# A change to a kernel

A Trainium2 kernel in Tile for eight cores. Each change is traced through the code before it is run; then its result is given, and at the end why.

## The reference

~~~python
import math
import jax, jax.numpy as jnp
from jax import lax
import numpy as np
D_MODEL = 1024
BATCH = 1
SEQ = 1024
DEPTH = 1
CHUNK = 64
N_META = 16
N_SB_HEADS = 8
SB_HEAD_DIM = 64
SB_WIDTH = N_SB_HEADS * SB_HEAD_DIM
CONV_CHANNELS = 512
CONV_KERNEL = 31
MIX_WIDTH = SB_WIDTH + CONV_CHANNELS
IN_COLS = 3 * SB_WIDTH + 2 * CONV_CHANNELS
D_FF = ((8 * D_MODEL // 3 + 255) // 256) * 256
QUERY_BLOCK = 128
EPS = 1e-6
kernel_name = "hybrid_stickbreak_conformer_conv_block"
def _rmsnorm(x, g):
    xf = x.astype(jnp.float32)
    y = xf * lax.rsqrt(jnp.mean(xf * xf, axis=-1, keepdims=True) + EPS)
    return (y * g.astype(jnp.float32)).astype(x.dtype)
def _layernorm(x, g, b):
    xf = x.astype(jnp.float32)
    mu = jnp.mean(xf, axis=-1, keepdims=True)
    var = jnp.mean(jnp.square(xf - mu), axis=-1, keepdims=True)
    y = (xf - mu) * lax.rsqrt(var + EPS)
    return (y * g.astype(jnp.float32) + b.astype(jnp.float32)).astype(x.dtype)
def _stick_breaking_attention(q, k, v):
    b, l, h, dh = q.shape
    n_blocks = -(-l // QUERY_BLOCK)
    lp = n_blocks * QUERY_BLOCK
    pad = [(0, 0), (0, lp - l), (0, 0), (0, 0)]
    q = jnp.pad(q, pad)
    k = jnp.pad(k, pad)
    v = jnp.pad(v, pad)
    scale = 1.0 / math.sqrt(dh)
    q_blocks = q.reshape(b, n_blocks, QUERY_BLOCK, h, dh).transpose(1, 0, 2, 3, 4)
    starts = jnp.arange(n_blocks, dtype=jnp.int32) * QUERY_BLOCK
    key_pos = jnp.arange(lp, dtype=jnp.int32)
    def one_block(args):
        qi, start = args
        z = jnp.einsum('bqhd,bkhd->bhqk', qi, k).astype(jnp.float32) * scale
        t = start + jnp.arange(QUERY_BLOCK, dtype=jnp.int32)
        mask = key_pos[None, :] < t[:, None]
        log_beta = jax.nn.log_sigmoid(z)
        log_1m_beta = jnp.where(mask, jax.nn.log_sigmoid(-z), 0.0)
        rev = lax.cumsum(log_1m_beta, axis=3, reverse=True)
        excl = jnp.concatenate([rev[..., 1:], jnp.zeros_like(rev[..., :1])], axis=-1)
        w = jnp.where(mask, jnp.exp(log_beta + excl), 0.0)
        return jnp.einsum('bhqk,bkhd->bqhd', w.astype(v.dtype), v)
    out = lax.map(one_block, (q_blocks, starts))
    out = out.transpose(1, 0, 2, 3, 4).reshape(b, lp, h, dh)
    return out[:, :l]
def _conformer_conv(a, gate, dw_w, dw_b, ln_g, ln_b):
    u = a * jax.nn.sigmoid(gate)
    c = u.shape[-1]
    u = lax.conv_general_dilated(
        u, dw_w.astype(u.dtype)[:, None, :], window_strides=(1,),
        padding=[(CONV_KERNEL - 1, 0)],
        dimension_numbers=('NWC', 'WIO', 'NWC'), feature_group_count=c)
    u = u + dw_b.astype(u.dtype)
    u = _layernorm(u, ln_g, ln_b)
    return jax.nn.silu(u)
def setup_float32(seed: int = 0) -> dict:
    key = jax.random.key(0)
    ks = jax.random.split(key, 16)
    f32 = jnp.float32
    nrm = lambda k, shape, s: jax.random.normal(k, shape, f32) * s
    return {
        "x": jax.random.normal(ks[0], (BATCH, SEQ, D_MODEL), f32),
        "meta_tokens": nrm(ks[1], (N_META, D_MODEL), 1.0),
        "mix_norm_g": 1.0 + nrm(ks[2], (DEPTH, D_MODEL), 0.02),
        "w_in": nrm(ks[3], (DEPTH, D_MODEL, IN_COLS), D_MODEL ** -0.5),
        "conv_dw_w": nrm(ks[4], (DEPTH, CONV_KERNEL, CONV_CHANNELS), CONV_KERNEL ** -0.5),
        "conv_dw_b": nrm(ks[5], (DEPTH, CONV_CHANNELS), 0.02),
        "conv_ln_g": 1.0 + nrm(ks[6], (DEPTH, CONV_CHANNELS), 0.02),
        "conv_ln_b": nrm(ks[7], (DEPTH, CONV_CHANNELS), 0.02),
        "w_out": nrm(ks[8], (DEPTH, MIX_WIDTH, D_MODEL), MIX_WIDTH ** -0.5),
        "ffn_norm_g": 1.0 + nrm(ks[9], (DEPTH, D_MODEL), 0.02),
        "w_gate": nrm(ks[10], (DEPTH, D_MODEL, D_FF), D_MODEL ** -0.5),
        "w_up": nrm(ks[11], (DEPTH, D_MODEL, D_FF), D_MODEL ** -0.5),
        "w_down": nrm(ks[12], (DEPTH, D_FF, D_MODEL), D_FF ** -0.5),
        "final_norm_g": 1.0 + nrm(ks[13], (D_MODEL,), 0.02),
    }
def reference_float32(x, meta_tokens, mix_norm_g, w_in, conv_dw_w, conv_dw_b, conv_ln_g, conv_ln_b,
              w_out, ffn_norm_g, w_gate, w_up, w_down, final_norm_g):
    b = x.shape[0]
    meta = jnp.broadcast_to(meta_tokens.astype(x.dtype)[None], (b, N_META, D_MODEL))
    h = jnp.concatenate([meta, x], axis=1)
    l = h.shape[1]
    for i in range(DEPTH):
        hn = _rmsnorm(h, mix_norm_g[i])
        proj = jnp.einsum('bld,dc->blc', hn, w_in[i])
        q, k, v, ca, cg = jnp.split(
            proj, [SB_WIDTH, 2 * SB_WIDTH, 3 * SB_WIDTH, 3 * SB_WIDTH + CONV_CHANNELS], axis=-1)
        heads = lambda t: t.reshape(b, l, N_SB_HEADS, SB_HEAD_DIM)
        attn = _stick_breaking_attention(heads(q), heads(k), heads(v)).reshape(b, l, SB_WIDTH)
        conv = _conformer_conv(ca, cg, conv_dw_w[i], conv_dw_b[i], conv_ln_g[i], conv_ln_b[i])
        mixed = jnp.concatenate([attn, conv], axis=-1)
        h = h + jnp.einsum('blc,cd->bld', mixed, w_out[i])
        hn = _rmsnorm(h, ffn_norm_g[i])
        g = jnp.einsum('bld,df->blf', hn, w_gate[i])
        u = jnp.einsum('bld,df->blf', hn, w_up[i])
        h = h + jnp.einsum('blf,fd->bld', jax.nn.silu(g) * u, w_down[i])
    h = _rmsnorm(h, final_norm_g)
    return h[:, N_META:]
_drawn_inputs = setup_float32
def setup_float32(seed=0):
    import zlib
    import numpy as np
    out = dict(_drawn_inputs(seed))
    spreads = {}
    factors = {'mix_norm_g': 4.137,
     'conv_dw_b': 3.813,
     'conv_ln_g': 15.863,
     'conv_ln_b': 36.056,
     'ffn_norm_g': 4.37,
     'final_norm_g': 20.543}
    for name, (base, spread) in spreads.items():
        noise = np.random.default_rng([zlib.crc32(name.encode()), seed]).standard_normal(out[name].shape)
        drawn = base * np.exp(spread * noise) if base else spread * noise
        out[name] = __import__('jax').numpy.asarray(drawn.astype(out[name].dtype))
    for name, factor in factors.items():
        out[name] = (out[name] * factor).astype(out[name].dtype)
    return out
def setup_inputs():
    return {k: jnp.asarray(v).astype(jnp.bfloat16) for k, v in setup_float32(0).items()}
def reference(**inputs):
    out = reference_float32(**{k: v.astype(jnp.float32) for k, v in inputs.items()})
    return jax.tree.map(lambda v: v.astype(jnp.bfloat16), out)
~~~

## The kernel

This version passes the check below.

~~~python
import concourse.bass as bass
import concourse.tile as tile
from concourse import mybir
from concourse.kernels.custom_comms.mesh import tile_mesh_alltoall_device
from concourse.libnrt import PhysicalAddress, get_dma_mask_from_physical
from concourse.replica_groups import logical_to_physical_core_id
BF = mybir.dt.bfloat16
F32 = mybir.dt.float32
AF = mybir.ActivationFunctionType
OP = mybir.AluOpType
GROUPS = [list(range(8))]
EPS = 1e-6
D = 1024
KT = 8
NT = 1040
FF = 2816
NEG = -1.0e30
def input_shard_spec():
    ax = ("core_a", "core_b", "hbm")
    return {
        "x": (None, ax, None),
        "conv_dw_w": (None, None, ax),
        "conv_dw_b": (None, ax),
    }
def kernel(tc, ins, outs):
    nc = tc.nc
    out = outs[0]
    x = ins["x"][0]
    meta = ins["meta_tokens"]
    SZ = 190 * 1024
    with tc.sbuf_pool(name="s", bufs=1) as sp, tc.psum_pool(name="ps", bufs=1) as psum:
        WG, WU, WD, WO = 0, 45056, 90112, 135168
        R2 = WO + 16384
        class Region:
            def __init__(self, base, end):
                self.at, self.end = base, end
            def size(self, shape, dt):
                n = 1
                for k in shape[1:]:
                    n *= k
                n *= 4 if dt == F32 else 2
                return -(-n // 32) * 32
            def tile(self, shape, dt, name):
                n = self.size(shape, dt)
                t = sp.tile(shape, dt, name=name, offset=self.at, bufs=1)
                self.at += n
                assert self.at <= self.end, (name, self.at)
                return t
            def later(self, shape, dt, name):
                at = self.at
                self.at += self.size(shape, dt)
                assert self.at <= self.end, (name, self.at)
                return lambda: sp.tile(shape, dt, name=name, offset=at, bufs=1)
            def ring(self, shape, dt, name, bufs):
                n = self.size(shape, dt)
                base = self.at
                self.at += n * bufs
                assert self.at <= self.end, (name, self.at)
                cnt = [0]
                def get():
                    i = cnt[0]
                    cnt[0] += 1
                    return sp.tile(shape, dt, name=f"{name}_{i}", offset=base + (i % bufs) * n)
                return get
        C = Region(R2, SZ)
        xown = C.tile([128, D], BF, "xown")
        ident = C.tile([128, 128], BF, "ident")
        ones = C.tile([128, 128], BF, "ones")
        mhalf = C.tile([128, 1], F32, "mhalf")
        scr = C.tile([128, 2], F32, "scr")
        gfb = C.tile([128, 8], BF, "gfb")
        gf = C.tile([128, 8], F32, "gf")
        lng = C.tile([128, 4], BF, "lng")
        lnb = C.tile([128, 4], BF, "lnb")
        lngf = C.tile([128, 4], F32, "lngf")
        lnbf = C.tile([128, 4], F32, "lnbf")
        gm = C.tile([128, KT], BF, "gm")
        glb = C.tile([128, D], BF, "glb")
        apk = C.tile([128, 4, 128], BF, "apk")
        cmx = C.tile([128, 4, 128], BF, "cmx")
        R3 = C.at
        B = Region(R3, SZ)
        A = Region(WD, WD + 45056)
        hm = [B.tile([128, 2, 128], BF, f"hm{i}") for i in range(4)]
        hall = [B.tile([128, 8, 2, 128], BF, f"hall{i}") for i in range(4)]
        win = B.tile([128, KT, 5, 64], BF, "win")
        MT = B.at
        mt = B.tile([16, D], BF, "mt")
        mxs = B.tile([16, D], BF, "mxs")
        f32ring = B.ring([128, 512], F32, "f32", 4)
        print("proj end", B.at, SZ, flush=True)
        junk = sp.tile([128, D], BF, name="junk", offset=WD + 36000)
        xs = sp.tile([128, D], BF, name="xs", offset=WD + 38048)
        qT = A.tile([128, D], BF, "qT")
        kT = A.tile([128, D], BF, "kT")
        kmt = A.tile([128, 240], BF, "kmt")
        onesp = A.tile([128, 240], BF, "onesp")
        identp = A.tile([128, 240], BF, "identp")
        tri = A.tile([128, 128], BF, "tri")
        tri16 = A.tile([128, 128], BF, "tri16")
        hmeta = A.tile([128, KT, 16], BF, "hmeta")
        nones = A.tile([128, 128], BF, "nones")
        mask = A.tile([128, 128], BF, "mask")
        vsb = A.tile([128, 8, 64], BF, "vsb")
        vm = A.tile([128, 8, 64], BF, "vm")
        vmeta = A.tile([128, 64], BF, "vmeta")
        mgs = A.tile([128, 16], F32, "mgs")
        mtg = A.tile([64, 16], F32, "mtg")
        U = A.tile([128, 15 + NT // 2], BF, "U")
        sw = A.tile([128, 16, 2, 64], BF, "sw")
        i2 = A.tile([128, 64], BF, "i2")
        dw = A.tile([31, 2, 64], BF, "dw")
        w2 = A.tile([128, 32], BF, "w2")
        dwb = A.tile([128, 1], BF, "dwb")
        dwbf = A.tile([128, 1], F32, "dwbf")
        sm = A.tile([128, 8], F32, "sm")
        sm2 = A.tile([128, 8], F32, "sm2")
        st6 = A.tile([128, 6], F32, "st6")
        mv = A.tile([128, 4], F32, "mv")
        apay = A.tile([128, 8, 64], BF, "apay")
        arecv = A.tile([128, 8, 64], BF, "arecv")
        cn = A.tile([128, 512], BF, "cn")
        make_SP = A.later([128, 4736], BF, "SP")
        make_LB = A.later([128, 4736], BF, "LB")
        make_C = A.later([128, 3840], BF, "C")
        print("att end", A.at, WD + 45056, flush=True)
        wo = sp.tile([128, KT, D], BF, name="wo", offset=WO)
        wg = sp.tile([128, KT, FF], BF, name="wg", offset=WG)
        wu = sp.tile([128, KT, FF], BF, name="wu", offset=WU)
        chunks = [(i * 512, min(512, FF - i * 512)) for i in range(6)]
        ET = mybir.EngineType
        region = tc.manual_schedule()
        region.__enter__()
        if True:
            uses = {}
            def bank(name, shape, dt, *banks):
                k = uses.get(banks, 0)
                uses[banks] = k + 1
                return psum.tile(shape, dt, name=f"{name}_{banks[0]}_{k}", offset=2048 * banks[k % len(banks)])
            qk = [bank("qk", [128, 512], F32, g) for g in range(2)]
            ccp = [bank("cc", [128, 512], F32, 2 + g) for g in range(2)]
            def rstd(dst, tmp, src, n):
                nc.gpsimd.tensor_scalar(tmp, src, EPS, None, op0=OP.add)
                nc.gpsimd.tensor_tensor(out=dst, in0=tmp, in1=mhalf[:n], op=OP.pow)
            wos = ins["w_out"][0].rearrange("(kt p) n -> p kt n", p=128)
            wgs = ins["w_gate"][0].rearrange("(kt p) n -> p kt n", p=128)
            wus = ins["w_up"][0].rearrange("(kt p) n -> p kt n", p=128)
            wlist = []
            for kt in (4, 5, 6, 7, 0, 1, 2, 3):
                wlist.append((wo[:, kt], wos[:, kt], wo[:, kt, 0:1]))
            for (o, n) in chunks:
                for dst, src in ((wg, wgs), (wu, wus)):
                    step = 4 if n < 512 else 1 if o < 1536 else 2
                    for k in range(0, KT, step):
                        wlist.append((dst[:, k : k + step, o : o + n], src[:, k : k + step, o : o + n], dst[:, k, o : o + 1]))
            wpos = [0]
            def weights(upto):
                for d, s, _ in wlist[wpos[0] : upto]:
                    nc.sync.dma_start(out=d, in_=s)
                wpos[0] = max(wpos[0], upto)
            def hold(src, copy):
                g = wlist[wpos[0]][2]
                copy(g[0 : src.shape[0]], src)
            with tc.collective(replica_groups=GROUPS, shared_outs=[h[:] for h in hall], sems=4) as cc:
                nc.sync.dma_start(out=xown[:], in_=x[:, :])
                nc.scalar.dma_start(out=mt[:], in_=meta[:, :])
                nc.scalar.dma_start(out=gm[:], in_=ins["mix_norm_g"][0].rearrange("(kt p) -> p kt", p=128), allow_slow_non_contiguous=True)
                pid = nc.sync.partition_id()
                win_src = ins["w_in"][0].rearrange("(kt p) (f e) -> p kt f e", p=128, f=5)
                def load_win(f):
                    nc.sync.dma_start(out=win[:, :, f], in_=win_src[:, :, f, bass.ds(pid * 64, 64)])
                for f in (0, 1, 3, 4):
                    load_win(f)
                nc.vector.memset(apay[:], 0.0)
                nc.vector.memset(scr[:], 0.0)
                nc.vector.memset(mhalf[:], -0.5)
                nc.vector.memset(ones[:], 1.0)
                nc.vector.memset(nones[:], -1.0)
                nc.vector.memset(mask[:], 0.0)
                nc.vector.memset(w2[:], 0.0)
                nc.vector.memset(U[:, 0:15], 0.0)
                nc.vector.memset(qT[64:128], 0.0)
                nc.vector.memset(kT[64:128], 0.0)
                nc.vector.memset(vmeta[:], 0.0)
                nc.vector.memset(kmt[:], 0.0)
                nc.vector.memset(identp[:], 0.0)
                nc.vector.memset(onesp[:], 0.0)
                nc.vector.memset(onesp[:, 112:128], -1.0)
                nc.scalar.activation(scr[:, 1:2], scr[:, 0:1], AF.Softplus)
                nc.gpsimd.memset(ident[:], 1.0)
                nc.gpsimd.affine_select(ident[:], ident[:], pattern=[[1, 128]], compare_op=OP.is_equal, fill=0.0, base=0, channel_multiplier=-1)
                for k in range(2):
                    nc.gpsimd.dma_start(out=dw[:, k], in_=ins["conv_dw_w"][0])
                dwb_src = ins["conv_dw_b"][0].rearrange("(c o) -> c o", o=1)
                nc.gpsimd.dma_start(out=dwb[0:64], in_=dwb_src, allow_slow_non_contiguous=True)
                nc.scalar.activation(junk[:, 0:576], xown[:, 0:576], AF.Square, scale=1.0 / 32.0, accum_out=sm[:, 0:1])
                nc.vector.scalar_tensor_tensor(junk[:, 576:1024], in0=xown[:, 576:1024], scalar=1.0 / 1024.0, in1=xown[:, 576:1024], op0=OP.mult, op1=OP.mult, accum_out=sm[:, 3:4])
                nc.vector.scalar_tensor_tensor(sm[:, 1:2], in0=sm[:, 0:1], scalar=EPS, in1=sm[:, 3:4], op0=OP.add, op1=OP.add)
                nc.gpsimd.tensor_tensor(out=sm[:, 2:3], in0=sm[:, 1:2], in1=mhalf[:], op=OP.pow)
                nc.scalar.activation(mxs[:], mt[:], AF.Square, scale=1.0 / 32.0, accum_out=sm2[:16, 0:1])
                warm = bank("warm", [128, 512], F32, 4)
                def warmup(n):
                    for _ in range(n):
                        nc.tensor.matmul(warm[:], lhsT=apay[:, 0:2].rearrange("p a b -> p (a b)"), rhs=apay[:].rearrange("p a b -> p (a b)"), start=True, stop=True)
                warmup(9)
                for q in range(4):
                    s = slice(q * 256, q * 256 + 256)
                    nc.vector.tensor_scalar(xs[:, s], xown[:, s], sm[:, 2:3], None, op0=OP.mult)
                for q in range(4):
                    hp = bank("hp", [128, 2, 128], BF, 6, 7)
                    for k in range(2):
                        kt = q * 2 + k
                        nc.tensor.transpose(hp[:, k], xs[:, kt * 128 : (kt + 1) * 128], ident[:])
                    (nc.vector.tensor_copy if q % 2 == 0 else nc.scalar.copy)(hm[q][:], hp[:])
                if True:
                    for q in range(4):
                        cc.remote_dma_broadcast_einops(hall[q][:].rearrange("p r k t -> p r (k t)"), hm[q][:].rearrange("p k t -> p (k t)"), remote_sem=cc.sems[q], repeat="R p f -> S p R f")
                    nc.vector.tensor_copy(win[:, 0, 2, 0:1], hm[3][:, 0, 0:1])
                    load_win(2)
                    nc.sync.dma_start(out=dwb[64:128], in_=dwb_src, allow_slow_non_contiguous=True)
                    nc.sync.dma_start(out=lng[:], in_=ins["conv_ln_g"][0].rearrange("(j p) -> p j", p=128), allow_slow_non_contiguous=True)
                    nc.sync.dma_start(out=lnb[:], in_=ins["conv_ln_b"][0].rearrange("(j p) -> p j", p=128), allow_slow_non_contiguous=True)
                    nc.sync.dma_start(out=gfb[:], in_=ins["ffn_norm_g"][0].rearrange("(kt p) -> p kt", p=128), allow_slow_non_contiguous=True)
                    weights(32)
                    warmup(8)
                    rstd(sm2[:16, 2:3], sm2[:16, 1:2], sm2[:16, 0:1], 16)
                    for f in (0, 1):
                        nc.vector.tensor_tensor(out=win[:, :, f], in0=win[:, :, f], in1=gm[:].unsqueeze(2).broadcast_to([128, KT, 64]), op=OP.mult)
                    nc.vector.tensor_scalar(mxs[:], mt[:], sm2[:16, 2:3], None, op0=OP.mult)
                    mp = bank("mp", [128, KT, 16], BF, 5)
                    for kt in range(KT):
                        nc.tensor.transpose(mp[:, kt], mxs[:, kt * 128 : (kt + 1) * 128], ident[:16, :16])
                    wt = bank("wt", [128, 32], BF, 4)
                    nc.tensor.transpose(wt[:, 0:31], dw[:].rearrange("j a c -> j (a c)"), ident[0:31, 0:31])
                    warm = bank("warm", [128, 512], F32, 7)
                    warmup(5)
                    nc.vector.tensor_copy(hmeta[:], mp[:])
                    nc.vector.tensor_copy(i2[0:64], ident[0:64, 0:64])
                    nc.vector.tensor_copy(i2[64:128], ident[64:128, 64:128])
                    nc.vector.tensor_copy(identp[:, 112:128], ident[:, 0:16])
                    nc.vector.tensor_scalar(w2[0:64, 1:32], wt[0:64, 0:31], 0.5, None, op0=OP.mult)
                    nc.vector.tensor_scalar(w2[64:128, 0:31], wt[64:128, 0:31], 0.5, None, op0=OP.mult)
                    for f in (3, 4, 2):
                        nc.vector.tensor_tensor(out=win[:, :, f], in0=win[:, :, f], in1=gm[:].unsqueeze(2).broadcast_to([128, KT, 64]), op=OP.mult)
                    nc.gpsimd.affine_select(mask[:], mask[:], pattern=[[1, 128]], compare_op=OP.is_gt, fill=NEG, base=0, channel_multiplier=-1)
                    nc.gpsimd.memset(tri[:], -1.0)
                    nc.gpsimd.affine_select(tri[:], tri[:], pattern=[[-1, 128]], compare_op=OP.is_gt, fill=0.0, base=0, channel_multiplier=1)
                    t16 = tri16[:].rearrange("p (b k) -> p b k", k=16)
                    nc.gpsimd.affine_select(t16, tri[:].rearrange("p (b k) -> p b k", k=16), pattern=[[16, 8], [0, 16]], compare_op=OP.is_ge, fill=0.0, base=15, channel_multiplier=-1)
                    for p2 in range(2):
                        st = 1 - p2
                        w2v = w2[:].rearrange("p (d two) -> p d two", two=2)[:, :, st : st + 1]
                        nc.gpsimd.tensor_tensor(
                            out=sw[:, :, p2, :],
                            in0=i2[:].unsqueeze(1).broadcast_to([128, 16, 64]),
                            in1=w2v.broadcast_to([128, 16, 64]),
                            op=OP.mult,
                        )
                    for q in range(4):
                        cc.wait_inc(cc.sems[q], 16, acquire=[hall[q][:]])
            def hseg(kt, g):
                return hall[kt // 2][:, 4 * g : 4 * g + 4, kt % 2, :]
            def htile(kt, r):
                return hall[kt // 2][:, r, kt % 2, :]
            def wcol(kt, f):
                return win[:, kt, f : f + 2].rearrange("p a b -> p (a b)")
            def mm(out_, kt, f, rhs):
                nc.tensor.matmul(out_, lhsT=wcol(kt, f), rhs=rhs, start=kt == 0, stop=kt == KT - 1)
            def gate(g, a, t, n, s0):
                nc.scalar.activation(t, g, AF.Tanh, scale=0.5)
                def mul():
                    for p in range(2):
                        nc.vector.scalar_tensor_tensor(
                            U[p * 64 : (p + 1) * 64, 15 + s0 : 15 + s0 + n // 2],
                            in0=t.rearrange("c (s two) -> c s two", two=2)[:, :, p],
                            scalar=1.0,
                            in1=a.rearrange("c (s two) -> c s two", two=2)[:, :, p],
                            op0=OP.add,
                            op1=OP.mult,
                        )
                return mul
            mq = bank("mq", [128, 3, 64], F32, 5)
            for kt in range(KT):
                mm(mq[:, 0, 0:16], kt, 0, hmeta[:, kt])
            for kt in range(KT):
                nc.tensor.matmul(mq[:16, 1, :], lhsT=hmeta[:, kt], rhs=win[:, kt, 2], start=kt == 0, stop=kt == KT - 1)
            for kt in range(KT):
                mm(mq[:, 2, 0:16], kt, 3, hmeta[:, kt])
            nc.vector.tensor_copy(kmt[0:64, 112:128], mq[64:128, 0, 0:16])
            nc.vector.tensor_copy(vmeta[:16], mq[:16, 1, :])
            nc.vector.tensor_copy(mgs[:], mq[:, 2, 0:16])
            def project_conv(g, lo, hi):
                for kt in range(lo, hi):
                    mm(ccp[g][:], kt, 3, hseg(kt, g))
            def project_qk(lo, hi):
                for g in (1, 0):
                    for kt in range(lo, hi):
                        mm(qk[g][:], kt, 0, hseg(kt, g))
            for q in range(4):
                project_qk(2 * q, 2 * q + 2)
                if q < 2:
                    for g in range(2):
                        project_conv(g, 2 * q, 2 * q + 2)
            vp = bank("vp", [128, 8, 64], F32, 7)
            def project_v(r):
                for kt in range(KT):
                    nc.tensor.matmul(vp[:, r], lhsT=htile(kt, r), rhs=win[:, kt, 2], start=kt == 0, stop=kt == KT - 1)
            vmp = bank("vmp", [128, 8, 64], F32, 6)
            for i in range(8):
                nc.tensor.matmul(vmp[:, i], lhsT=identp[:, 112 - 16 * i : 240 - 16 * i], rhs=vmeta[:], start=True, stop=True)
            for g in (1, 0):
                nc.vector.tensor_copy(kT[0:64, g * 512 : g * 512 + 512], qk[g][64:128])
                nc.scalar.copy(qT[0:64, g * 512 : g * 512 + 512], qk[g][0:64])
            nc.vector.tensor_copy(vm[:], vmp[:])
            cpay = sp.tile([64, 8, 128], BF, name="cpay", offset=MT)
            crecv = sp.tile([64, 8, 128], BF, name="crecv", offset=MT + 2048)
            SP, LB, CC = make_SP(), make_LB(), make_C()
            groups = [[(1, 7), (1, 5)], [(1, 6), (0, 2)], [(1, 4)], [(1, 3)], [(1, 2)], [(1, 1)], [(1, 0)], [(0, 3), (0, 1)], [(0, 0)], ["meta"]]
            where = {}
            for b, members in enumerate(groups):
                o = 0
                for m in members:
                    if m == "meta":
                        n = 128
                    else:
                        h, j = m
                        n = 128 * (4 * h + 4 - max(j, 4 * h))
                    where[m] = (b, o, n)
                    o += n
            def piece(t, m):
                b, o, n = where[m]
                return t[:, b * 512 + o : b * 512 + o + n]
            def width(b):
                return sum(where[m][2] for m in groups[b])
            later = {}
            at = 0
            for h in (1, 0):
                top = 4 * h + 3
                later[h, top] = piece(SP, (h, top))
                for j in reversed(range(top)):
                    n = where[h, j][2]
                    later[h, j] = CC[:, at : at + n] if (h, j) != (0, 0) else cn[:]
                    at += n
            def scores(b):
                z = bank("z", [128, 512], F32, 4, 5, 6)
                ops = []
                for m in groups[b]:
                    _, o, n = where[m]
                    if m == "meta":
                        for i in range(8):
                            ops.append((z[:, 0:128], kmt[:, 112 - 16 * i : 240 - 16 * i], qT[:, 128 * i : 128 * i + 128]))
                    else:
                        h, j = m
                        q0 = 128 * max(j, 4 * h)
                        ops.append((z[:, o : o + n], kT[:, 128 * j : 128 * j + 128], qT[:, q0 : q0 + n]))
                        if j >= 4 * h:
                            ops.append((z[:, o : o + 128], ident[:], mask[:]))
                for k, (d, l, r) in enumerate(ops):
                    nc.tensor.matmul(d, lhsT=l, rhs=r, start=k == 0, stop=k == len(ops) - 1)
                w = width(b)
                s32 = f32ring()
                nc.scalar.activation(s32[:, :w], z[:, :w], AF.Softplus, scale=0.125)
                nc.gpsimd.tensor_copy(SP[:, 512 * b : 512 * b + w], s32[:, :w])
                nc.vector.scalar_tensor_tensor(LB[:, 512 * b : 512 * b + w], in0=z[:, :w], scalar=0.125, in1=s32[:, :w], op0=OP.mult, op1=OP.subtract)
            def add_later(h, j):
                n, n1 = where[h, j][2], where[h, j + 1][2]
                s = piece(SP, (h, j))
                d = later[h, j]
                if n > n1:
                    nc.vector.tensor_copy(d[:, 0 : n - n1], s[:, 0 : n - n1])
                nc.vector.tensor_tensor(out=d[:, n - n1 : n], in0=s[:, n - n1 : n], in1=later[h, j + 1], op=OP.add)
            def weigh(b):
                p = bank("p", [128, 512], F32, 0, 1, 5, 6, 4)
                ops = []
                for m in groups[b]:
                    _, o, n = where[m]
                    d = p[:, o : o + n]
                    ops.append((d, tri16[:] if m == "meta" else tri[:], piece(SP, m)))
                    ops.append((d, ident[:], piece(LB, m)))
                    if m == "meta":
                        for i in range(8):
                            ops.append((d, onesp[:, 112 - 16 * i : 240 - 16 * i], later[i // 4, 0][:, 128 * (i % 4) : 128 * (i % 4) + 128]))
                    elif (m[0], m[1] + 1) in later:
                        s = later[m[0], m[1] + 1]
                        n1 = where[m[0], m[1] + 1][2]
                        ops.append((p[:, o + n - n1 : o + n], nones[:], s))
                for k, (d, l, r) in enumerate(ops):
                    nc.tensor.matmul(d, lhsT=l, rhs=r, start=k == 0, stop=k == len(ops) - 1)
                w = width(b)
                nc.scalar.activation(LB[:, 512 * b : 512 * b + w], p[:, :w], AF.Exp)
            def values(av, i):
                h = i // 4
                for j in range(i + 1):
                    c = 128 * (i - max(j, 4 * h))
                    nc.tensor.matmul(av[:, i], lhsT=piece(LB, (h, j))[:, c : c + 128], rhs=vsb[:, j], start=j == 0, stop=False)
                nc.tensor.matmul(av[:, i], lhsT=piece(LB, "meta"), rhs=vm[:, i], start=False, stop=True)
            def conv(cv, lo, hi):
                for d in range(lo, hi):
                    nc.tensor.matmul(cv[:], lhsT=sw[:, d].rearrange("p a b -> p (a b)"), rhs=U[:, d + 8 : d + 8 + 512], start=d == 0, stop=d == 15)
            def conv_send(cv):
                for p in range(2):
                    nc.scalar.activation(
                        cpay[:].rearrange("c r (s two) -> c (r s) two", two=2)[:, :, p],
                        cv[p * 64 : (p + 1) * 64],
                        AF.Identity,
                        bias=dwbf[p * 64 : (p + 1) * 64],
                    )
                hold(cpay[:, 0, 1:2], nc.scalar.copy)
                weights(46)
                tile_mesh_alltoall_device(tc, crecv[:], cpay[:], replica_groups=GROUPS)
            def conv_norm():
                ct = bank("ct", [128, 512], BF, 3)
                for c in range(8):
                    nc.tensor.transpose(ct[:, c * 64 : (c + 1) * 64], crecv[:, c], ident[0:64, 0:64])
                nc.vector.bn_stats(st6[:], ct[:])
                nc.vector.bn_aggr(mv[:, 0:2], st6[:])
                rstd(mv[:, 3:4], mv[:, 2:3], mv[:, 1:2], 128)
                return ct
            def conv_affine(ct):
                nc.vector.scalar_tensor_tensor(mv[:, 2:3], in0=mv[:, 0:1], scalar=-1.0, in1=mv[:, 3:4], op0=OP.mult, op1=OP.mult)
                nc.scalar.activation(cn[:], ct[:], AF.Identity, scale=mv[:, 3:4], bias=mv[:, 2:3])
            def conv_silu():
                ctb = bank("ctb", [128, 4, 128], BF, 2)
                for j in range(4):
                    nc.tensor.transpose(ctb[:, j], cn[:, j * 128 : (j + 1) * 128], ident[:])
                for j in range(4):
                    nc.scalar.activation(cmx[:, j], ctb[:, j], AF.Silu, scale=lngf[:, j : j + 1], bias=lnbf[:, j : j + 1])
            def out_residual(m):
                nc.tensor.matmul(ho[m // 4][:, m % 4], lhsT=xown[:, m * 128 : (m + 1) * 128], rhs=ident[:], start=m % 4 == 0, stop=False)
            def out_conv(m):
                hm = ho[m // 4][:, m % 4]
                cs = slice(m * 128, (m + 1) * 128)
                for j in range(4):
                    nc.tensor.matmul(hm, lhsT=wo[:, 4 + j, cs], rhs=cmx[:, j], start=False, stop=False)
            fills = [lambda kt=kt: project_conv(0, kt, kt + 1) for kt in range(4, 8)]
            fills += [lambda kt=kt: project_conv(1, kt, kt + 1) for kt in range(4, 8)]
            fills += [lambda r=r: project_v(r) for r in range(8)]
            def fill(n):
                for _ in range(n):
                    if fills:
                        fills.pop(0)()
            adds = {1: [(1, 6)], 2: [(1, 5)], 3: [(1, 4)], 4: [(1, 3)], 5: [(1, 2)], 6: [(1, 1)], 7: [(1, 0), (0, 2)], 8: [(0, 1)], 9: [(0, 0)]}
            for b in range(10):
                scores(b)
                if b:
                    for h, j in adds.get(b - 1, ()):
                        add_later(h, j)
                fill(2)
            add_later(0, 1)
            add_later(0, 0)
            fill(20)
            nc.gpsimd.tensor_copy(dwbf[:], dwb[:])
            nc.gpsimd.tensor_copy(lngf[:], lng[:])
            nc.gpsimd.tensor_copy(lnbf[:], lnb[:])
            nc.gpsimd.tensor_copy(gf[:], gfb[:])
            gate(mgs[64:128], mgs[0:64], mtg[:], 16, 0)()
            t0_, t1_ = f32ring(), f32ring()
            gate(ccp[0][64:128], ccp[0][0:64], t0_[0:64], 512, 8)()
            gate(ccp[1][64:128], ccp[1][0:64], t1_[0:64], 512, 264)()
            nc.scalar.copy(vsb[:], vp[:])
            cv = bank("cv", [128, 512], F32, 2)
            for b in range(4):
                weigh(b)
            conv(cv, 0, 16)
            conv_send(cv)
            for b in (4, 5, 6, 9, 7, 8):
                weigh(b)
            nc.scalar.activation(scr[:, 1:2], scr[:, 0:1], AF.Silu)
            av = bank("av", [128, 8, 64], F32, 7)
            for i in (7, 6, 5, 4, 3, 2, 1, 0):
                values(av, i)
            nc.vector.tensor_copy(apay[:], av[:])
            hold(apay[:, 0, 0:1], nc.vector.tensor_copy)
            tile_mesh_alltoall_device(tc, arecv[:], apay[:], replica_groups=GROUPS)
            ho = [bank("ho", [128, 4, 128], F32, 5 + i) for i in range(2)]
            for m in range(8):
                out_residual(m)
            ct = conv_norm()
            conv_affine(ct)
            conv_silu()
            for m in range(8):
                out_conv(m)
            ap = bank("ap", [128, 4, 128], BF, 0)
            for j in range(4):
                nc.tensor.transpose(ap[:, j], arecv[:, 2 * j : 2 * j + 2].rearrange("p a b -> p (a b)"), ident[:])
            nc.vector.tensor_copy(apk[:], ap[:])
            weights(len(wlist))
            F = Region(R3, SZ)
            hT = F.tile([128, 8, 128], BF, "hT")
            hTr = F.tile([128, 8, 128], BF, "hTr")
            sq = F.tile([128, 8, 128], BF, "sq")
            aT = F.tile([128, 22, 128], BF, "aT")
            oL = F.tile([128, 512], BF, "oL")
            oR = F.tile([128, 512], BF, "oR")
            t0 = F.tile([128, 512], F32, "t0")
            junk2 = F.tile([128, 512], BF, "junk2")
            ms = F.tile([128, 4], F32, "ms")
            ms3 = F.tile([128, 6], F32, "ms3")
            rs = F.tile([128, 128], F32, "rs")
            re = F.tile([128, 128], F32, "re")
            idf = F.tile([128, 128], F32, "idf")
            gr = F.ring([128, 4, 128], F32, "gs", 2)
            slr = F.ring([128, 4, 128], F32, "sl", 2)
            ur = F.ring([128, 4, 128], F32, "us", 2)
            for m in range(8):
                hm = ho[m // 4][:, m % 4]
                for j in range(4):
                    nc.tensor.matmul(hm, lhsT=wo[:, j, m * 128 : (m + 1) * 128], rhs=apk[:, j], start=False, stop=j == 3 and m % 4 == 3)
                if m % 4 == 3:
                    nc.vector.tensor_tensor(out=hT[:, m - 3 : m + 1], in0=ho[m // 4][:], in1=gf[:, m - 3 : m + 1].unsqueeze(2).broadcast_to([128, 4, 128]), op=OP.mult)
                    nc.scalar.activation(sq[:, m - 3 : m + 1], ho[m // 4][:], AF.Square, scale=1.0 / 32.0)
                    nc.scalar.copy(hTr[:, m - 3 : m + 1], ho[m // 4][:])
        if True:
            wd = sp.tile([128, 22, D], BF, name="wd", offset=WD)
            wds = ins["w_down"][0].rearrange("(f p) n -> p f n", p=128)
            nc.sync.dma_start(out=glb[:], in_=ins["final_norm_g"].rearrange("(o n) -> o n", o=1).broadcast_to([128, D]))
            for i in range(2):
                s = slice(i * 512, (i + 1) * 512)
                for f in range(0, 22, 2):
                    nc.sync.dma_start(out=wd[:, f : f + 2, s], in_=wds[:, f : f + 2, s])
            def up(ci):
                o, n = chunks[ci]
                nf = n // 128
                g = bank("g", [128, 4, 128], F32, 2, 3)
                u = bank("u", [128, 4, 128], F32, 0, 1)
                for kt in range(KT):
                    for f in range(nf):
                        nc.tensor.matmul(g[:, f], lhsT=wg[:, kt, o + f * 128 : o + f * 128 + 128], rhs=hT[:, kt], start=kt == 0 and f == 0, stop=kt == KT - 1 and f == nf - 1)
                if ci == 0:
                    ss = bank("ss", [128, 2, 128], F32, 4)
                    for m in range(8):
                        nc.tensor.matmul(ss[:, 0, 0:1], lhsT=sq[:, m], rhs=ones[:, 0:1], start=m == 0, stop=m == 7)
                    nc.vector.tensor_scalar(ms[:, 2:3], ss[:, 0, 0:1], EPS, None, op0=OP.add)
                    nc.gpsimd.tensor_tensor(out=ms[:, 3:4], in0=ms[:, 2:3], in1=mhalf[:], op=OP.pow)
                    nc.vector.tensor_copy(re[:], ms[:, 3:4].broadcast_to([128, 128]))
                    nc.vector.tensor_copy(idf[:], ident[:])
                for kt in range(KT):
                    for f in range(nf):
                        nc.tensor.matmul(u[:, f], lhsT=wu[:, kt, o + f * 128 : o + f * 128 + 128], rhs=hT[:, kt], start=kt == 0 and f == 0, stop=kt == KT - 1 and f == nf - 1)
                if ci == 0:
                    nc.tensor.matmul(ss[:, 1], lhsT=re[:], rhs=idf[:], start=True, stop=True)
                    nc.vector.tensor_copy(rs[:], ss[:, 1])
                gs, sl, us = gr(), slr(), ur()
                rb = rs[:].unsqueeze(1).broadcast_to([128, nf, 128])
                nc.vector.tensor_tensor(out=gs[:, :nf], in0=g[:, :nf], in1=rb, op=OP.mult)
                nc.scalar.activation(sl[:, :nf], gs[:, :nf], AF.Silu)
                nc.vector.tensor_tensor(out=us[:, :nf], in0=u[:, :nf], in1=rb, op=OP.mult)
                nc.vector.tensor_tensor(out=aT[:, ci * 4 : ci * 4 + nf], in0=us[:, :nf], in1=sl[:, :nf], op=OP.mult)
            for ci in range(6):
                up(ci)
            root = nc.partition_id(engines=[ET.SP, ET.Activation])
            dn = [bank("dn", [128, 512], F32, 5 + i) for i in range(2)]
            for i in range(2):
                for m in range(4):
                    nc.tensor.matmul(dn[i][:, m * 128 : (m + 1) * 128], lhsT=hTr[:, i * 4 + m], rhs=ident[:], start=m == 0, stop=False)
                for f in range(22):
                    nc.tensor.matmul(dn[i][:], lhsT=aT[:, f], rhs=wd[:, f, i * 512 : (i + 1) * 512], start=False, stop=f == 21)
                nc.scalar.activation(junk2[:], dn[i][:], AF.Square, scale=1.0 / 32.0, accum_out=ms3[:, i : i + 1])
                if i == 0:
                    nc.vector.tensor_tensor(out=t0[:], in0=dn[0][:], in1=glb[:, 0:512], op=OP.mult)
            nc.vector.scalar_tensor_tensor(ms3[:, 2:3], in0=ms3[:, 0:1], scalar=EPS, in1=ms3[:, 1:2], op0=OP.add, op1=OP.add)
            nc.gpsimd.tensor_tensor(out=ms3[:, 3:4], in0=ms3[:, 2:3], in1=mhalf[:], op=OP.pow)
            nc.vector.tensor_scalar(oL[:], t0[:], ms3[:, 3:4], None, op0=OP.mult)
            nc.vector.scalar_tensor_tensor(oR[:], in0=dn[1][:], scalar=ms3[:, 3:4], in1=glb[:, 512:1024], op0=OP.mult, op1=OP.mult)
            nc.sync.dma_start(out=out[0, 0:128, 0:512], in_=oL[:])
            nc.scalar.dma_start(out=out[0, 0:128, 512:1024], in_=oR[:])
            parts = [oL, oR]
            every = [sp.tile([128, 7, 512], BF, name=f"every{i}", offset=WO + 7168 * i) for i in range(2)]
            with tc.collective(replica_groups=GROUPS, shared_outs=[e[:] for e in every], sems=14) as cc:
                for arm in tc.SwitchCoreId([mybir.EngineType.Pool], n=128):
                    rank = arm.logical % 8
                    first = arm.logical - rank
                    to = logical_to_physical_core_id(first, arm.node_id_4)
                    if rank:
                        pa = PhysicalAddress.from_phys(to, node_id=arm.node_id_4)
                        for i in range(2):
                            cc.remote_dma(
                                every[i][:, rank - 1],
                                parts[i][:],
                                remote_sem=cc.sems[i * 7 + rank - 1],
                                pid=pa.pnc,
                                routing_id=pa.rid,
                                dma_engine_mask=get_dma_mask_from_physical(int(arm) % 128, to),
                            )
                    else:
                        cc.wait_entry_barrier(synchronizes=[e[:] for e in every])
                        for i in range(2):
                            for r in range(1, 8):
                                src = logical_to_physical_core_id(first + r, arm.node_id_4)
                                n = bin(get_dma_mask_from_physical(src, to)).count("1")
                                cc.wait_inc(cc.sems[i * 7 + r - 1], n, acquire=[every[i][:, r - 1]])
            with tc.If(root == 0):
                for i in range(2):
                    for r in range(1, 8):
                        eng = nc.sync if r % 2 else nc.scalar
                        eng.dma_start(out=out[0, r * 128 : (r + 1) * 128, i * 512 : (i + 1) * 512], in_=every[i][:, r - 1])
            region.__exit__(None, None, None)
~~~

## The check

Each version is built for the chip and then run in the instruction-level simulator with its race detector on. The run must end, and the outputs must be finite and agree with the reference within bounds. A version can fail by a data race, a semaphore race, a deadlock, NaN or inf, wrong values, a read of memory that it has not written, or a refusal by the build. The simulator fills memory that was never written with NaN and refuses most reads of bytes that still belong to an earlier tile. Tile gives a tile its slot at its first write; tiles of one tag take their slots in the order in which the code first writes them, while other ready work may be reordered; a deadlock over slots is found when the kernel is built. The race detector takes semaphore waits and drains, with what follows from them, as order. Queue order serves between TensorE's matmuls and transposes, except in the row-tile case below; on another engine it does not order a compute instruction's write after an earlier compute instruction's read, whatever the distance. It also counts as data races, when nothing orders them, two engines on one PSUM bank and 32-partition quadrant, reads included; two matmuls from different row tiles of one tiling mode into one bank and quadrant; and two Pool instructions in which different Q7 cores both read or both write the same 16 partitions, the cores being counted from each operand's start partition. A wait on an engine's compute instruction covers its earlier compute instructions. Most reads of SBUF or PSUM bytes last written under another tensor's name are refused, padding included.

## Change 1, to the kernel above

~~~diff
--- before.py
+++ after.py
@@ -186,7 +186,7 @@
                 nc.vector.memset(identp[:], 0.0)
                 nc.vector.memset(onesp[:], 0.0)
                 nc.vector.memset(onesp[:, 112:128], -1.0)
-                nc.scalar.activation(scr[:, 1:2], scr[:, 0:1], AF.Softplus)
+                nc.scalar.activation(scr[:, 1:2], scr[:, 0:1], AF.Tanh)
                 nc.gpsimd.memset(ident[:], 1.0)
                 nc.gpsimd.affine_select(ident[:], ident[:], pattern=[[1, 128]], compare_op=OP.is_equal, fill=0.0, base=0, channel_multiplier=-1)
                 for k in range(2):
@@ -198,6 +198,7 @@
                 nc.vector.scalar_tensor_tensor(sm[:, 1:2], in0=sm[:, 0:1], scalar=EPS, in1=sm[:, 3:4], op0=OP.add, op1=OP.add)
                 nc.gpsimd.tensor_tensor(out=sm[:, 2:3], in0=sm[:, 1:2], in1=mhalf[:], op=OP.pow)
                 nc.scalar.activation(mxs[:], mt[:], AF.Square, scale=1.0 / 32.0, accum_out=sm2[:16, 0:1])
+                rstd(sm2[:16, 2:3], sm2[:16, 1:2], sm2[:16, 0:1], 16)
                 warm = bank("warm", [128, 512], F32, 4)
                 def warmup(n):
                     for _ in range(n):
@@ -222,25 +223,22 @@
                     nc.sync.dma_start(out=lnb[:], in_=ins["conv_ln_b"][0].rearrange("(j p) -> p j", p=128), allow_slow_non_contiguous=True)
                     nc.sync.dma_start(out=gfb[:], in_=ins["ffn_norm_g"][0].rearrange("(kt p) -> p kt", p=128), allow_slow_non_contiguous=True)
                     weights(32)
-                    warmup(8)
-                    rstd(sm2[:16, 2:3], sm2[:16, 1:2], sm2[:16, 0:1], 16)
+                    warmup(6)
+                    nc.scalar.mul(mxs[:], mt[:], sm2[:16, 2:3])
                     for f in (0, 1):
                         nc.vector.tensor_tensor(out=win[:, :, f], in0=win[:, :, f], in1=gm[:].unsqueeze(2).broadcast_to([128, KT, 64]), op=OP.mult)
-                    nc.vector.tensor_scalar(mxs[:], mt[:], sm2[:16, 2:3], None, op0=OP.mult)
                     mp = bank("mp", [128, KT, 16], BF, 5)
                     for kt in range(KT):
                         nc.tensor.transpose(mp[:, kt], mxs[:, kt * 128 : (kt + 1) * 128], ident[:16, :16])
                     wt = bank("wt", [128, 32], BF, 4)
                     nc.tensor.transpose(wt[:, 0:31], dw[:].rearrange("j a c -> j (a c)"), ident[0:31, 0:31])
-                    warm = bank("warm", [128, 512], F32, 7)
-                    warmup(5)
                     nc.vector.tensor_copy(hmeta[:], mp[:])
                     nc.vector.tensor_copy(i2[0:64], ident[0:64, 0:64])
                     nc.vector.tensor_copy(i2[64:128], ident[64:128, 64:128])
                     nc.vector.tensor_copy(identp[:, 112:128], ident[:, 0:16])
                     nc.vector.tensor_scalar(w2[0:64, 1:32], wt[0:64, 0:31], 0.5, None, op0=OP.mult)
                     nc.vector.tensor_scalar(w2[64:128, 0:31], wt[64:128, 0:31], 0.5, None, op0=OP.mult)
-                    for f in (3, 4, 2):
+                    for f in (3, 4):
                         nc.vector.tensor_tensor(out=win[:, :, f], in0=win[:, :, f], in1=gm[:].unsqueeze(2).broadcast_to([128, KT, 64]), op=OP.mult)
                     nc.gpsimd.affine_select(mask[:], mask[:], pattern=[[1, 128]], compare_op=OP.is_gt, fill=NEG, base=0, channel_multiplier=-1)
                     nc.gpsimd.memset(tri[:], -1.0)
@@ -279,16 +277,6 @@
                             op1=OP.mult,
                         )
                 return mul
-            mq = bank("mq", [128, 3, 64], F32, 5)
-            for kt in range(KT):
-                mm(mq[:, 0, 0:16], kt, 0, hmeta[:, kt])
-            for kt in range(KT):
-                nc.tensor.matmul(mq[:16, 1, :], lhsT=hmeta[:, kt], rhs=win[:, kt, 2], start=kt == 0, stop=kt == KT - 1)
-            for kt in range(KT):
-                mm(mq[:, 2, 0:16], kt, 3, hmeta[:, kt])
-            nc.vector.tensor_copy(kmt[0:64, 112:128], mq[64:128, 0, 0:16])
-            nc.vector.tensor_copy(vmeta[:16], mq[:16, 1, :])
-            nc.vector.tensor_copy(mgs[:], mq[:, 2, 0:16])
             def project_conv(g, lo, hi):
                 for kt in range(lo, hi):
                     mm(ccp[g][:], kt, 3, hseg(kt, g))
@@ -296,22 +284,38 @@
                 for g in (1, 0):
                     for kt in range(lo, hi):
                         mm(qk[g][:], kt, 0, hseg(kt, g))
+            mq = bank("mq", [128, 3, 64], F32, 5)
             for q in range(4):
+                for g in range(2):
+                    if q == 3:
+                        project_conv(g, 2 * q, 2 * q + 2)
                 project_qk(2 * q, 2 * q + 2)
-                if q < 2:
-                    for g in range(2):
+                if q == 0:
+                    for kt in range(KT):
+                        mm(mq[:, 0, 0:16], kt, 0, hmeta[:, kt])
+                    for kt in range(KT):
+                        mm(mq[:, 2, 0:16], kt, 3, hmeta[:, kt])
+                for g in range(2):
+                    if q < 3:
                         project_conv(g, 2 * q, 2 * q + 2)
+            nc.vector.tensor_copy(kmt[0:64, 112:128], mq[64:128, 0, 0:16])
+            nc.vector.tensor_copy(mgs[:], mq[:, 2, 0:16])
+            nc.vector.tensor_tensor(out=win[:, :, 2], in0=win[:, :, 2], in1=gm[:].unsqueeze(2).broadcast_to([128, KT, 64]), op=OP.mult)
+            mul_m = gate(mgs[64:128], mgs[0:64], mtg[:], 16, 0)
+            t0_, t1_ = f32ring(), f32ring()
+            mul_0 = gate(ccp[0][64:128], ccp[0][0:64], t0_[0:64], 512, 8)
+            mul_1 = gate(ccp[1][64:128], ccp[1][0:64], t1_[0:64], 512, 264)
+            nc.scalar.activation(scr[:, 1:2], scr[:, 0:1], AF.Softplus)
+            mul_m()
+            mul_0()
             vp = bank("vp", [128, 8, 64], F32, 7)
             def project_v(r):
                 for kt in range(KT):
                     nc.tensor.matmul(vp[:, r], lhsT=htile(kt, r), rhs=win[:, kt, 2], start=kt == 0, stop=kt == KT - 1)
-            vmp = bank("vmp", [128, 8, 64], F32, 6)
-            for i in range(8):
-                nc.tensor.matmul(vmp[:, i], lhsT=identp[:, 112 - 16 * i : 240 - 16 * i], rhs=vmeta[:], start=True, stop=True)
             for g in (1, 0):
                 nc.vector.tensor_copy(kT[0:64, g * 512 : g * 512 + 512], qk[g][64:128])
                 nc.scalar.copy(qT[0:64, g * 512 : g * 512 + 512], qk[g][0:64])
-            nc.vector.tensor_copy(vm[:], vmp[:])
+            mul_1()
             cpay = sp.tile([64, 8, 128], BF, name="cpay", offset=MT)
             crecv = sp.tile([64, 8, 128], BF, name="crecv", offset=MT + 2048)
             SP, LB, CC = make_SP(), make_LB(), make_C()
@@ -405,8 +409,7 @@
                         AF.Identity,
                         bias=dwbf[p * 64 : (p + 1) * 64],
                     )
-                hold(cpay[:, 0, 1:2], nc.scalar.copy)
-                weights(46)
+                weights(50)
                 tile_mesh_alltoall_device(tc, crecv[:], cpay[:], replica_groups=GROUPS)
             def conv_norm():
                 ct = bank("ct", [128, 512], BF, 3)
@@ -423,8 +426,11 @@
                 ctb = bank("ctb", [128, 4, 128], BF, 2)
                 for j in range(4):
                     nc.tensor.transpose(ctb[:, j], cn[:, j * 128 : (j + 1) * 128], ident[:])
+                y, th = f32ring(), f32ring()
                 for j in range(4):
-                    nc.scalar.activation(cmx[:, j], ctb[:, j], AF.Silu, scale=lngf[:, j : j + 1], bias=lnbf[:, j : j + 1])
+                    nc.vector.tensor_scalar(y[:, j * 128 : (j + 1) * 128], ctb[:, j], lngf[:, j : j + 1], lnbf[:, j : j + 1], op0=OP.mult, op1=OP.add)
+                nc.scalar.activation(th[:], y[:], AF.Tanh)
+                nc.vector.scalar_tensor_tensor(cmx[:].rearrange("p a b -> p (a b)"), in0=th[:], scalar=1.0, in1=y[:], op0=OP.add, op1=OP.mult)
             def out_residual(m):
                 nc.tensor.matmul(ho[m // 4][:, m % 4], lhsT=xown[:, m * 128 : (m + 1) * 128], rhs=ident[:], start=m % 4 == 0, stop=False)
             def out_conv(m):
@@ -432,9 +438,9 @@
                 cs = slice(m * 128, (m + 1) * 128)
                 for j in range(4):
                     nc.tensor.matmul(hm, lhsT=wo[:, 4 + j, cs], rhs=cmx[:, j], start=False, stop=False)
-            fills = [lambda kt=kt: project_conv(0, kt, kt + 1) for kt in range(4, 8)]
-            fills += [lambda kt=kt: project_conv(1, kt, kt + 1) for kt in range(4, 8)]
-            fills += [lambda r=r: project_v(r) for r in range(8)]
+            cv = bank("cv", [128, 512], F32, 2)
+            fills = [lambda r=r: project_v(r) for r in range(8)]
+            fills += [lambda d=d: conv(cv, d, d + 1) for d in range(16)]
             def fill(n):
                 for _ in range(n):
                     if fills:
@@ -445,26 +451,34 @@
                 if b:
                     for h, j in adds.get(b - 1, ()):
                         add_later(h, j)
-                fill(2)
+                fill(1)
             add_later(0, 1)
             add_later(0, 0)
             fill(20)
             nc.gpsimd.tensor_copy(dwbf[:], dwb[:])
-            nc.gpsimd.tensor_copy(lngf[:], lng[:])
-            nc.gpsimd.tensor_copy(lnbf[:], lnb[:])
+            nc.gpsimd.tensor_scalar(lngf[:], lng[:], 0.5, None, op0=OP.mult)
+            nc.gpsimd.tensor_scalar(lnbf[:], lnb[:], 0.5, None, op0=OP.mult)
             nc.gpsimd.tensor_copy(gf[:], gfb[:])
-            gate(mgs[64:128], mgs[0:64], mtg[:], 16, 0)()
-            t0_, t1_ = f32ring(), f32ring()
-            gate(ccp[0][64:128], ccp[0][0:64], t0_[0:64], 512, 8)()
-            gate(ccp[1][64:128], ccp[1][0:64], t1_[0:64], 512, 264)()
+            conv_send(cv)
+            mv_ = bank("mv", [128, 64], F32, 3)
+            for kt in range(KT):
+                nc.tensor.matmul(mv_[:16], lhsT=hmeta[:, kt], rhs=win[:, kt, 2], start=kt == 0, stop=kt == KT - 1)
+            nc.vector.tensor_copy(vmeta[:16], mv_[:16])
+            nc.scalar.activation(scr[:, 1:2], scr[:, 0:1], AF.Exp)
             nc.scalar.copy(vsb[:], vp[:])
-            cv = bank("cv", [128, 512], F32, 2)
-            for b in range(4):
+            for b in range(3):
                 weigh(b)
-            conv(cv, 0, 16)
-            conv_send(cv)
-            for b in (4, 5, 6, 9, 7, 8):
+            vmp = bank("vmp", [128, 8, 64], F32, 3)
+            for i in range(8):
+                nc.tensor.matmul(vmp[:, i], lhsT=identp[:, 112 - 16 * i : 240 - 16 * i], rhs=vmeta[:], start=True, stop=True)
+            nc.vector.tensor_copy(vm[:], vmp[:])
+            for b in (3, 4, 5, 9):
                 weigh(b)
+            ct = conv_norm()
+            conv_affine(ct)
+            for b in (6, 7, 8):
+                weigh(b)
+            conv_silu()
             nc.scalar.activation(scr[:, 1:2], scr[:, 0:1], AF.Silu)
             av = bank("av", [128, 8, 64], F32, 7)
             for i in (7, 6, 5, 4, 3, 2, 1, 0):
@@ -475,9 +489,6 @@
             ho = [bank("ho", [128, 4, 128], F32, 5 + i) for i in range(2)]
             for m in range(8):
                 out_residual(m)
-            ct = conv_norm()
-            conv_affine(ct)
-            conv_silu()
             for m in range(8):
                 out_conv(m)
             ap = bank("ap", [128, 4, 128], BF, 0)
~~~

### Trace

1. Hunks in order.
 - The first `scr` activation becomes Tanh.
 - `rstd` on `sm2` moves up, ahead of `warm`.
 - `warmup(8)` becomes 6; `mxs` is now written by `nc.scalar.mul`; the bank 7 `warm` goes; the `gm` multiply of `win` f=2 leaves its loop.
 - `mq` (bank 5) moves between projections and loses its `[:16, 1]` part. All of `project_conv` moves out of `fills`, gates come early with `t0_, t1_` first in `f32ring`, and f=2 is scaled there. `vmp` leaves bank 6.
 - `conv_send` loses `hold`; `weights(46)` becomes 50.
 - `conv_silu` becomes tanh on ring tiles `y, th`, with `lngf`/`lnbf` halved.
 - `cv` (bank 2) is filled in `fills`; `mv_` and `vmp` use bank 3; `conv_norm`/`conv_affine` go between `weigh(9)` and `weigh(6)`, and `conv_silu` before `av`.

2. `rstd(sm2[:16, 2:3], ...)`: are its inputs written by then? `sm2[:16, 0:1]` is the `accum_out` of the Square on the line just above, and `mhalf` was set by `nc.vector.memset(mhalf[:], -0.5)`. Both Pool operands are SBUF. Yes.

3. `nc.scalar.mul(mxs[:], mt[:], sm2[:16, 2:3])` has a [16,1] pointer multiplier. The Trainium skill states that ScalarE's scale may be an immediate or a per-partition pointer, so the operand is legal for the engine. Does the rewrite of `mxs` race with the earlier Square writing `mxs`? The multiply needs `sm2` column 2, from Pool's pow, from column 0, from that Square; a semaphore chain orders the pair. The PE transposes that read `mxs` come later.

4. The bank 7 `warm` removed: bank 7 holds `hp` k=1,3, then `vp`. `hp` k=3 is read by `nc.scalar.copy` into `hm[3]`, long before `vp`. No wait that anything needs goes with the warm matmuls. Bank 4: `warm` ends with six matmuls, then `wt`, read into `w2`, then `z` k=0.

5. Projection loop. q=0: qk kt 0,1; `mq` slot 0 kt 0..7, then slot 2; conv kt 0,1. q=1: qk 2,3, conv 2,3. q=2: qk 4,5, conv 4,5. q=3: conv 6,7 first, then qk 6,7. Each of `ccp[0]`, `ccp[1]` gets kt 0..7 once with start at 0 and stop at 7. Do open groups share a bank? qk are banks 0,1, cc 2,3, mq 5; the two mq groups run one after the other and the first is complete when the second's start clears the bits. `mq` follows `mp` in bank 5, whose reader `hmeta` is copied first. Nothing is lost.

6. `win` f=2: the scaling comes after the loop. Who reads f=2 before? `mq[:16, 1, :]` did and is gone; `wcol(kt, 0)` reads f 0,1 and `wcol(kt, 3)` reads 3,4. `project_v` and `mv_` come later in the code. So every f=2 reader sees scaled weights, and `load_win(2)` precedes the multiply.

7. Gates. `mul_m` reads `mgs`, copied from `mq` above, and `mtg`. U columns: 15..22, 23..278, 279..534, plus zeros in 0..14. `mul_1` is called after the kT/qT copies, before `scores(0)`. The conv reads `U[:, d+8 : d+520]`, last trip 23..534, inside 535 columns. All three muls precede the first fill in code.

8. `f32ring` has 4 slots: t0_ is 0, t1_ is 1, scores b takes (b+2)%4. b=2 reuses slot 0 after `mul_0`, b=3 slot 1 after `mul_1`; b=9 is index 11, slot 3. `y` is index 12, slot 0, last used by b=6; `th` is 13, slot 1, last used by b=7. Could a slot wait on a reader coded later? No reader of an old holder follows.

9. `fills` holds 8 + 16 = 24. Ten `fill(1)` calls run v 0..7 and conv 0,1; `fill(20)` runs conv 2..15. So cv starts at d=0 and stops at 15, before `conv_send(cv)`. Bank 2: `ccp[0]`'s readers are tanh and `mul_0`, both earlier in code, so cv can take its slot. Bank 7's `vp` is filled in r order with one complete group at a time.

10. Bank 3 chain: `ccp[1]` (last read `mul_1`), `mv_` (read to `vmeta`), `vmp` (read to `vm`), `ct` (read by bn_stats and `conv_affine`). Each last reader is coded before the next first write. `mv_[:16]` is both written and read on 16 partitions; the rest of `vmeta` is the memset zero. Names differ by the count: `cc_3_0`, `mv_3_1`, `vmp_3_2`, `ct_3_3`. `vm` is read only in `values`, after.

11. `conv_send` without `hold`: does the DMA target anything live? `wg`, `wu` end at 90112, where WD begins, and no A or B tile lies below it, so `weights(50)` only starts earlier. The list has 8 + 48 + 8 + 8 + 4 = 76 entries; the later `hold(apay...)` uses entry 50, a `wu` row of chunk 2 not yet loaded, and its DMA overwrites the placed element. `dwbf` is copied before `conv_send`. `cpay` lies on `mt` and `crecv` on `mxs`, both long read.

12. `cn` has two uses: `later[0, 0]` is `cn[:]`. Does `conv_affine` destroy it too early? Readers of `later[i // 4, 0]` are only in the "meta" group, b=9. New order: 0,1,2, then 3,4,5,9, then `conv_affine`. Remaining groups: b=6 (1,0) reads `later[1,1]`; b=7 holds (0,3), with no (0,4) entry, and (0,1), which reads `later[0,2]`; b=8 reads `later[0,1]`. None reads cn, and Tile makes the ScalarE write wait for PE's reads.

13. `p` banks run 0,1,5,6,4,0,1,5,6,4, and `ho` takes 5 and 6 after all of them. `ctb` in bank 2 follows `conv_send`'s reads of cv; `av` in bank 7 follows `vsb`'s read of vp.

14. `conv_silu` values: y = 0.5·(cn·g + b), then (tanh(y)+1)·y, which equals silu of 2y. Both pointer scalars are fp32, ctb is one PSUM input, and th and y are SBUF tiles at partition 0. `cmx` gets 512 bf16 columns before `out_conv`. The removed later `ct = conv_norm()` leaves one call of each. F tiles over the ring are first written after `out_conv`.

15. Weighing: no read lacks a writer, and no slot cycle was found. The riskiest access is `conv_affine` writing `cn` while three weighs remain; the order `for b in (3, 4, 5, 9)` closes it. The early start of `cv` in bank 2 is closed by `mul_0()` ahead of `fills`. The forecast is a pass.

Verdict before the run: it passes the check (chance of passing: 86 in 100).

### Result

The version passed the check.

## Why change 1 passed

A near version produced NaN or inf:

~~~text
concourse.bass_interp.WorkerFailure: Worker process crashed during simulation: 1 (exit code 1), 2 (exit code 1), 3 (exit code 1), 4 (exit code 1)
Worker 1 raised bass_rust.NonfiniteError: dt.float32@ho_5_2_767_set:[[512, 128], [1, 512]]_acted has 517 nonfinite elements, 0.78887939453125%
(The other workers' errors are in this exception's `raised`, and on stderr.)
~~~

From that version to this one:

~~~diff
--- before.py
+++ after.py
@@ -473,9 +473,9 @@
                 nc.tensor.matmul(vmp[:, i], lhsT=identp[:, 112 - 16 * i : 240 - 16 * i], rhs=vmeta[:], start=True, stop=True)
             nc.vector.tensor_copy(vm[:], vmp[:])
-            for b in (3, 4, 5, 6):
+            for b in (3, 4, 5, 9):
                 weigh(b)
             ct = conv_norm()
             conv_affine(ct)
-            for b in (9, 7, 8):
+            for b in (6, 7, 8):
                 weigh(b)
             conv_silu()
~~~

The most fragile place is `cn`, which carries two values. `later[h, j] = CC[:, at : at + n] if (h, j) != (0, 0) else cn[:]` makes it the sum of the softplus terms over key blocks 0 to 3 for query half 0 (`h` counts halves of the queries, not heads), and `conv_affine` overwrites it with the normalised convolution. The sum's only reader is the "meta" group, b=9, through `later[i // 4, 0]`.

In this version `for b in (3, 4, 5, 9):` runs that read before `conv_affine(ct)`. Groups 6, 7 and 8 read `later[1, 1]`, `later[0, 2]` and `later[0, 1]`, all in `CC`.

The near version differs only in having 6 there and 9 after `conv_affine`. Tile orders accesses as the code writes them, so nothing races, but b=9 then multiplies `onesp`, whose columns 112 to 127 hold -1, by normalised conv values of either sign. The exponent for queries 0 to 511 can then turn positive and large, so `AF.Exp` can write huge weights into `LB`. The message names only `ho`. The likely path to the message is `values`, `apay`, the all-to-all, `apk`, the `ho` accumulation, then the `AF.Square` activation that reads it, where the error names `ho_5_2_767_set` and `_acted` with 517 nonfinite elements, 0.78887939453125% of 128 × 512. The rule, from the code: a reused buffer must be rewritten after the last coded reader of its old value.

The trace in hindsight. Step 12 decided it: it names both uses of `cn`, its only reader b=9, and the new order. Step 3 says the column-0 value comes "from that Square" and derives the `mxs` order correctly. Recounts hold: 24 fills; 76 list entries; `y` at ring index 12, `th` at 13; U columns ending at 534.

Step 4 says "Bank 4: `warm` ends with six matmuls, then `wt`", which matches the code. Step 12's "(0,3), with no (0,4) entry" also matches. 

The pass settles the bank 2 and bank 3 reuse, the ring slots and the earlier `weights(50)` in the simulator; no run on a chip is shown.

To carry over. When a change moves a write into a buffer that also holds an earlier value under the same name, list every coded reader of the old value, aliases such as `later[0, 0]` included, and check that each comes before the write; Tile's ordering keeps such a mistake race-free, so only wrong or nonfinite values reveal it.
